# A change to a kernel

A Trainium2 kernel in Tile. Each change is traced through the code before it is run; then its result is given, and at the end why.

## The inputs

From the reference program:

~~~python
D_MODEL = 1024
BATCH = 1
SEQ = 512
DEPTH = 1
CHUNK = 64
Q_BLOCK = 128
HEAD_DIM = 64
N_HEADS_SB = 8
N_HEADS_FOX = 8
D_SB = N_HEADS_SB * HEAD_DIM
D_FOX = N_HEADS_FOX * HEAD_DIM
N_BRANCH = 2
IN_SIZES = (D_SB, D_SB, D_SB, D_SB,
            D_FOX, D_FOX, D_FOX, D_FOX,
            N_HEADS_FOX,
            N_BRANCH * D_MODEL)
D_IN = sum(IN_SIZES)
EPS = 1e-6
NEG_BIG = -1e30
N_MEM = 256
MIX_WIDTH = D_MODEL
DA_WIDTH = MIX_WIDTH // 2
CV_WIDTH = MIX_WIDTH - DA_WIDTH
DA_HEADS = 4
DA_VDIM = DA_WIDTH // DA_HEADS
DA_QKDIM = DA_VDIM // 2
ROT_DIM = DA_QKDIM // 4
ROPE_THETA = 500000.0
CV_KERNEL = 31
X_HEADS = 4
X_HEAD_DIM = D_MODEL // X_HEADS
D_FF = 2816
FFN_KERNEL = 3
Q_COLS = DA_HEADS * 2 * DA_QKDIM
K_COLS = DA_HEADS * 2 * DA_QKDIM
V_COLS = DA_HEADS * DA_VDIM
CV_COLS = 2 * CV_WIDTH
IN_COLS = Q_COLS + K_COLS + V_COLS + CV_COLS
_drawn_inputs = setup_inputs
def setup_inputs(seed=0):
    out = dict(first_inputs(seed))
    for name, value in second_inputs(seed + 1).items():
        if name != "x":
            out[name + "_2"] = value
    return out
def setup_inputs(seed=0):
    import zlib
    import numpy as np
    out = dict(_drawn_inputs(seed))
    spreads = {}
    factors = {'norm_g': 5.564,
     'b_gate': 8.0,
     'norm_mix_g_2': 3.1,
     'lam_q1_2': 8.0,
     'lam_k1_2': 2.839,
     'subln_g_2': 5.929,
     'cv_dw_b_2': 3.525,
     'cv_ln_g_2': 6.006,
     'cv_ln_b_2': 6.723,
     'norm_cross_g_2': 8.0,
     'norm_mem_g_2': 8.0,
     'norm_ffn_g_2': 3.988,
     'norm_final_g_2': 2.855}
    for name, (base, spread) in spreads.items():
        noise = np.random.default_rng([zlib.crc32(name.encode()), seed]).standard_normal(out[name].shape)
        drawn = base * np.exp(spread * noise) if base else spread * noise
        out[name] = __import__('jax').numpy.asarray(drawn.astype(out[name].dtype))
    for name, factor in factors.items():
        out[name] = (out[name] * factor).astype(out[name].dtype)
    return out
~~~

## The kernel

This version passes the check below. Parts that the changes do not touch are left out, as marked.

~~~python
from contextlib import ExitStack
import concourse.bass as bass
import concourse.tile as tile
from concourse import mybir
from concourse._compat import with_exitstack
F32 = mybir.dt.float32
F32R = mybir.dt.float32r
BF16 = mybir.dt.bfloat16
I32 = mybir.dt.int32
AF = mybir.ActivationFunctionType
ALU = mybir.AluOpType
AX = mybir.AxisListType
PSUM = bass.MemoryType.PSUM
DRAM = bass.MemoryType.DRAM
P = 128
T = 512
NT = 4
D = 1024
KD = 8
NM = 256
NF = 22
EPS = 1e-6
NEG = -1e30
LAM_INIT = 0.2
PI = 3.1415925
C2PI = (6.28125, 0.0019350051879882812, 3.019813448190689e-07)
UNITS = {}
N_UNITS = 0
def _add(name, n):
    global N_UNITS
    UNITS[name] = N_UNITS
    N_UNITS += n
for _name, _n in (
    ("shift", 8), ("scale", 8), ("mgate", 8), ("va", 4), ("za", 4), ("zb", 4), ("qa", 4), ("ka", 4),
    ("wf", 1), ("vb", 4), ("qb", 4), ("kb", 4), ("g", 16), ("osb", 4), ("ofox", 4), ("wout", 8),
    ("u2", 8), ("v2", 4), ("q2", 4), ("k2", 4), ("mk", 8), ("mv", 8), ("wo2c", 4), ("wo2a", 4), ("cq", 8), ("co", 8),
# ... lines 37 to 39 left out
VEC = {}
N_VEC = 0
def _vadd(name, n):
    global N_VEC
    VEC[name] = (N_VEC, n)
    N_VEC += n
# ... lines 46 to 52 left out
CST = {"ident": (0, 128), "freq": (128, 8), "msb": (136, 128), "mfox": (264, 128), "sel": (392, 1024)}
N_CST = 1416
START_LO = "D"
AR_BUFS = 4
B1_LO = "DP"
B2_LO = "DP"
DENSE_LO = "DP"
FFN_LO = "DP"
CONV_POOL = 7
QK_BUFS = 7
N_ZB = 3
TR_TAG = "pv"
HT_TAG = "z"
CP_BUFS = 6
END_POOL = ((1, 2, 3, 4, 5, 6), (2, 5))
END_PAIRS = (0, 2, 4, 6)
CQ_PS = "zlzlllll"
GLU_LO = "PPD"
MIX = "u0 u1 u2 u3 q0 f0 q1 f1 v1 v0 f3 b0 b1 c b3 f2 l b2"
@with_exitstack
def block_kernel(ctx, tc, wts, vec, c_row, lam_v, cst, x_t, mem_t, mem_n, pos, out):
    nc = tc.nc
    pe, act, dve, pool = nc.tensor, nc.scalar, nc.vector, nc.gpsimd
    def f32(ap):
        return ap.bitcast(F32)
    const = ctx.enter_context(tc.tile_pool(name="const", bufs=1))
    wrp = ctx.enter_context(tc.tile_pool(name="wr", bufs=3))
    whp = ctx.enter_context(tc.tile_pool(name="wh", bufs=3))
    wlp = ctx.enter_context(tc.tile_pool(name="wl", bufs=3))
    hp = ctx.enter_context(tc.tile_pool(name="h", bufs=24))
    smp = ctx.enter_context(tc.tile_pool(name="small", bufs=2))
    dramp = ctx.enter_context(tc.tile_pool(name="dram", bufs=1, space=DRAM))
    ps = ctx.enter_context(tc.tile_pool(name="ps", bufs=1, space=PSUM))
    def ps_lin(n=T):
        return ps.tile([P, n], F32, tag="lin", bufs=3, name="lin")
    def ps_z():
        return ps.tile([P, T], F32, tag="z", bufs=3, name="z")
    def ps_pv():
        return ps.tile([P, T], F32, tag="pv", bufs=1, name="pv")
    def ps_sm():
        return ps.tile([P, T], F32, tag="sm", bufs=1, name="sm")
    def htile(dt=F32R):
        return hp.tile([P, T], dt, tag="h", name="h")
    def mm(o, lhsT, rhs, start, stop):
        pe.matmul(o, lhsT=lhsT, rhs=rhs, start=start, stop=stop, skip_group_check=True)
    def load(i, n=D):
        raw = wrp.tile([P, D], F32, tag="wr", name="wr")
        nc.sync.dma_start(out=raw[:, :n], in_=wts[i, :, :n])
        return raw
    lo_on = {"D": dve, "P": pool}
    lo_seq = ["D", 0]
    def lo_engine():
        lo_seq[1] += 1
        return lo_on[lo_seq[0][lo_seq[1] % len(lo_seq[0])]]
    def split(raw, n=D):
        hi = whp.tile([P, D], F32R, tag="wh", name="wh")
        lo = wlp.tile([P, D], F32R, tag="wl", name="wl")
        act.copy(out=hi[:, :n], in_=raw[:, :n])
        lo_engine().tensor_tensor(out=lo[:, :n], in0=raw[:, :n], in1=f32(hi[:, :n]), op=ALU.subtract)
        return hi, lo
    def unit(name, j, n=D):
        return split(load(UNITS[name] + j, n), n)
    def mm3(o, wh, wl, xh, xl, start, stop):
        mm(o, wh, xh, start, False)
        mm(o, wh, xl, False, False)
        mm(o, wl, xh, False, stop)
    def lin_k(o, w, off, xs, start=True, stop=True):
        wh, wl = w
        n = len(xs)
        for j, (xh, xl) in enumerate(xs):
            c = slice(off + j * P, off + (j + 1) * P)
            mm3(o, wh[:, c], wl[:, c], xh, xl, start and j == 0, stop and j == n - 1)
    def chunk(name, c, xs, ps_=None):
        o = (ps_ or ps_lin)()
        lin_k(o, unit(name, c), 0, xs)
        return o
    def tok(name, xs, parts=(0,), ps_=None):
        banks = {p: [o(), o()] for p, o in zip(parts, ps_ or [ps_lin] * len(parts))}
        for kk in range(2):
# ... lines 132 to 143 left out
        return [banks[p] for p in parts]
    def split_sb(src, hi=None, lo=None):
        hi = htile() if hi is None else hi
        lo = htile() if lo is None else lo
        act.copy(out=hi, in_=src)
        dve.tensor_tensor(out=lo, in0=src, in1=f32(hi), op=ALU.subtract)
        return hi, lo
    def scaled_split(src, g):
        hi, lo = htile(), htile()
        act.activation(out=hi, in_=src, func=AF.Identity, scale=g)
        dve.scalar_tensor_tensor(out=lo, in0=src, scalar=g, in1=f32(hi), op0=ALU.mult, op1=ALU.subtract)
        return hi, lo
    vecs = const.tile([P, N_VEC], F32, name="vecs")
    idf = const.tile([P, P + 8], F32, name="idf")
    start = ExitStack()
    st = start.enter_context(tc.tile_pool(name="start", bufs=1))
    xt0 = st.tile([P, KD, T], F32, name="xt0")
    nc.sync.dma_start(out=vecs, in_=vec)
    nc.sync.dma_start(out=idf, in_=cst[:, :P + 8])
    def V(name, j=0, n=1):
        o = VEC[name][0] + j
        return vecs[:, o:o + n]
    def C(name):
        o, n = CST[name]
        return csts[:, o:o + n]
    ones = const.tile([P, P], F32, name="ones")
    dve.memset(ones, 1.0)
    warm = const.tile([P, 1], F32, name="warm")
# ... lines 172 to 174 left out
    identb = const.tile([P, P], BF16, name="identb")
    identr = const.tile([P, P], F32R, name="identr")
    act.copy(out=identr, in_=ident)
    msb = const.tile([P, P], BF16, name="msb")
    mfox = const.tile([P, P], BF16, name="mfox")
    def col_sums(accs):
        o = ps_sm()
        for a, acc in enumerate(accs):
            for i in range(NT):
                pe.matmul(o[:, a * NT + i:a * NT + i + 1], lhsT=acc[:, i * P:(i + 1) * P],
                          rhs=ones[:, 0:1], start=True, stop=True)
        return o[:, :len(accs) * NT]
    def rsq_v(o, v, eng=dve):
        w = o.shape[1]
        t = smp.tile([P, 16], F32, tag="rq", name="rq")[:, :w]
        act.activation(out=t, in_=v, func=AF.Sqrt)
        dve.reciprocal(out=o, in_=t)
        eng.tensor_tensor(out=t, in0=o, in1=o, op=ALU.mult)
        eng.tensor_tensor(out=t, in0=t, in1=v, op=ALU.mult)
        eng.tensor_scalar(out=t, in0=t, scalar1=-0.5, scalar2=1.5, op0=ALU.mult, op1=ALU.add)
        eng.tensor_tensor(out=o, in0=o, in1=t, op=ALU.mult)
    def rsq_bits(o, v):
        w = o.shape[1]
        y, t, g = (smp.tile([P, 16], F32, tag="rq" + n, name="rq")[:, :w] for n in "ytg")
        dve.tensor_scalar(out=y.bitcast(I32), in0=v.bitcast(I32), scalar1=1, scalar2=None,
                          op0=ALU.arith_shift_right)
        dve.tensor_scalar(out=y.bitcast(I32), in0=y.bitcast(I32), scalar1=-1, scalar2=0x5F3759DF,
                          op0=ALU.mult, op1=ALU.add)
        dve.tensor_scalar(out=g, in0=v, scalar1=-0.5, scalar2=None, op0=ALU.mult)
        for n in range(3):
            dve.tensor_tensor(out=t, in0=y, in1=y, op=ALU.mult)
            dve.tensor_tensor(out=t, in0=t, in1=g, op=ALU.mult)
            dve.scalar_tensor_tensor(out=o if n == 2 else y, in0=t, scalar=1.5, in1=y, op0=ALU.add, op1=ALU.mult)
    def rsq(o, src, n, eng=dve):
        v = smp.tile([P, 16], F32, tag="rv", name="rv")[:, :o.shape[1]]
        dve.tensor_scalar(out=v, in0=src, scalar1=1.0 / n, scalar2=EPS, op0=ALU.mult, op1=ALU.add)
        rsq_v(o, v, eng)
    def bcast_mm(col, b, nt=NT, eng=dve):
        ch = smp.tile([P, NT], F32R, tag="bch", name="bch")
        cl = smp.tile([P, NT], F32R, tag="bcl", name="bcl")
        act.copy(out=ch[:, :nt], in_=col)
        eng.tensor_tensor(out=cl[:, :nt], in0=col, in1=f32(ch[:, :nt]), op=ALU.subtract)
        for i in range(nt):
            o = b[:, i * P:(i + 1) * P]
            mm(o, ch[:, i:i + 1].to_broadcast([P, P]), identr, i == 0, False)
            mm(o, cl[:, i:i + 1].to_broadcast([P, P]), identr, False, i == nt - 1)
    def bcast(col, o, nt=NT, eng=dve):
        b = ps_sm()
        bcast_mm(col, b, nt, eng)
        act.copy(out=o, in_=b[:, :nt * P])
    def add_squares(acc, src, first, scale=1.0):
        if first:
            act.activation(out=acc, in_=src, func=AF.Square, scale=scale)
        else:
            q = smp.tile([P, T], F32, tag="sq", name="sq")
            act.activation(out=q, in_=src, func=AF.Square, scale=scale)
            pool.tensor_tensor(out=acc, in0=acc, in1=q, op=ALU.add)
    kv_d = dramp.tile([4, P, D], F32, name="kv_d")
    ma_d = dramp.tile([KD, P, T], F32, name="ma_d")
    shift = const.tile([P, KD], F32, name="shift")
    gain = const.tile([P, KD], F32, name="gain")
    mgate = const.tile([P, KD], F32, name="mgate")
    crow = st.tile([1, D], F32, name="crow")
    nc.sync.dma_start(out=crow, in_=c_row)
    cb = st.tile([P, D], F32, name="cb")
    ms = []
    mrc = st.tile([P, 2], F32, name="mrc")
    mrb = st.tile([P, NM], F32, name="mrb")
    def memory():
        mem_r = mem_t.rearrange("(k p) m -> p k m", p=P)
        msum = st.tile([P, 2], F32, name="msum")
        for j in range(2):
            raw = st.tile([P, D], F32, tag="mr", bufs=4, name="mr")
            nc.sync.dma_start(out=raw.rearrange("p (k m) -> p k m", k=4), in_=mem_r[:, 4 * j:4 * j + 4])
            for a in range(2):
                hi, lo = htile(), htile()
                src = raw[:, a * T:(a + 1) * T]
                for e in range(2):
                    k = 4 * j + 2 * a + e
                    m = slice(e * NM, (e + 1) * NM)
                    g = V("g_mem", k)
                    act.activation(out=hi[:, m], in_=src[:, m], func=AF.Identity, scale=g)
                    dve.scalar_tensor_tensor(out=lo[:, m], in0=src[:, m], scalar=g, in1=f32(hi[:, m]),
                                             op0=ALU.mult, op1=ALU.subtract)
                    ms.append((hi[:, m], lo[:, m]))
        for i in range(2):
            raw = st.tile([P, D], F32, tag="mr", bufs=4, name="mr")
            nc.sync.dma_start(out=raw, in_=mem_n[i * P:(i + 1) * P])
            act.activation(out=raw, in_=raw, func=AF.Square, accum_out=msum[:, i:i + 1])
        rsq(mrc, msum, D)
        bcast(mrc, mrb, 2)
    def mem_k(c):
        o = ps_lin()
        lin_k(o[:, :NM], unit("mk", c), 0, ms)
        q = st.tile([P, NM], F32, tag="kvo", bufs=2, name="kvo")
        dve.tensor_tensor(out=q, in0=o[:, :NM], in1=mrb, op=ALU.mult)
        nc.gpsimd.dma_start(out=kv_d[c // 4, :, (c % 4) * NM:(c % 4 + 1) * NM], in_=q)
    def mem_v(h):
        o = ps_lin()
        for kk in range(2):
            wh, wl = unit("mv", 2 * h + kk)
            for j in range(4):
                k = 4 * kk + j
                xh, xl = ms[k]
                c = slice(j * 256, (j + 1) * 256)
                for i in range(2):
                    oo = o[:, i * 256:(i + 1) * 256]
                    t = slice(i * P, (i + 1) * P)
                    mm(oo, xh[:, t], wh[:, c], k == 0 and i == 0, False)
                    mm(oo, xh[:, t], wl[:, c], False, False)
                    mm(oo, xl[:, t], wh[:, c], False, k == 7)
        for i in range(2):
            q = st.tile([P, NM], F32, tag="kvo", bufs=2, name="kvo")
            act.activation(out=q, in_=o[:, i * 256:(i + 1) * 256], func=AF.Copy, scale=mrc[:, i:i + 1])
            nc.gpsimd.dma_start(out=kv_d[2 + i, :, h * 256:(h + 1) * 256], in_=q)
    lo_seq[:] = START_LO, -1
    memory()
    for a in range(2):
        o = ps_lin()
        mm(o, ones[0:1], crow[:, a * T:(a + 1) * T], True, True)
        act.copy(out=cb[:, a * T:(a + 1) * T], in_=o)
    gain0 = st.tile([P, KD], F32, name="gain0")
    dve.scalar_tensor_tensor(out=gain0, in0=V("b_scale", 0, KD), scalar=1.0, in1=V("norm_g", 0, KD),
                             op0=ALU.add, op1=ALU.mult)
    mod = st.tile([P, 2 * KD], F32, name="mod")
    def ada(j):
        for n, name in enumerate(("shift", "scale")):
            r = st.tile([P, D], F32, tag="ar", bufs=AR_BUFS, name="ar")
            nc.sync.dma_start(out=r, in_=wts[UNITS[name] + j])
            dve.scalar_tensor_tensor(out=r, in0=r, scalar=1.0, in1=cb, op0=ALU.mult, op1=ALU.mult,
                                     accum_out=mod[:, 2 * j + n:2 * j + n + 1])
        act.activation(out=shift[:, j:j + 1], in_=mod[:, 2 * j:2 * j + 1], func=AF.Identity, bias=V("b_shift", j))
        act.activation(out=gain[:, j:j + 1], in_=mod[:, 2 * j + 1:2 * j + 2], func=AF.Identity, scale=V("norm_g", j),
                       bias=gain0[:, j:j + 1])
    def row_norm():
        cs = ps_sm()
        for k in range(KD):
            q = st.tile([P, T], F32, tag="xq", bufs=4, name="xq")
            act.activation(out=q, in_=xt0[:, k], func=AF.Square)
            for i in range(NT):
                mm(cs[:, i:i + 1], q[:, i * P:(i + 1) * P], ones[:, 0:1], k == 0 and i == 0, k == KD - 1)
        xrc = st.tile([P, NT], F32, name="xrc")
        rsq(xrc, cs[:, :NT], D)
        xrb = st.tile([P, T], F32, name="xrb")
        bcast(xrc, xrb)
        return xrb
    hs = []
    for j in range(KD):
        mem_k(j)
        if j == 0:
            for k in range(0, KD, 2):
                nc.sync.dma_start(out=xt0[:, k:k + 2], in_=x_t[k * P:(k + 2) * P].rearrange("(k p) t -> p k t", p=P))
        ada(j)
        if j == 1:
            xrb = row_norm()
        if j % 2:
            mem_v(j // 2)
    for j in range(KD):
        xk = xt0[:, j]
        dve.tensor_tensor(out=xk, in0=xk, in1=xrb, op=ALU.mult)
        act.activation(out=xk, in_=xk, func=AF.Identity, scale=gain[:, j:j + 1], bias=shift[:, j:j + 1])
        hs.append(split_sb(xk))
    csts = st.tile([P, D], F32, tag="ar", bufs=AR_BUFS, name="csts")
    nc.sync.dma_start(out=csts[:, :CST["sel"][0]], in_=cst[:, :CST["sel"][0]])
    dve.tensor_copy(out=identb, in_=ident)
    dve.tensor_copy(out=msb, in_=C("msb"))
    dve.tensor_copy(out=mfox, in_=C("mfox"))
    start.close()
    ROWS = (((0, 0),), ((1, 0), (3, 384)), ((2, 0),))
    BW = (512, 512, 256)
    COLS = (((3, 0),), ((2, 0), (0, 384)), ((1, 0),))
    E, O = slice(0, 64), slice(64, 128)
    class Lows:
        def __init__(self, ap, n=2):
            self.t, self.n = [], 0
            for j in range(n):
                le, lo = (ap.tile([P, T], F32R, name=f"kl{j}{x}") for x in "eo")
                pool.memset(f32(le[O]), 0.0)
                pool.memset(f32(lo[E]), 0.0)
                self.t.append((le, lo))
        def next(self):
            self.n += 1
            return self.t[self.n % len(self.t)]
    def qk_tiles(ap, lows, n=8):
        return [ap.tile([P, T], F32R, tag="qk", bufs=n, name="qk") for _ in range(4)] + [lows.next()]
    def q_stack(o, scale, qe, qo):
        act.activation(out=qe[E], in_=o[E], func=AF.Copy, scale=scale)
        act.activation(out=qo[O], in_=o[O], func=AF.Copy, scale=scale)
        dve.scalar_tensor_tensor(out=qe[O], in0=o[E], scalar=scale, in1=f32(qe[E]), op0=ALU.mult, op1=ALU.subtract)
        dve.scalar_tensor_tensor(out=qo[E], in0=o[O], scalar=scale, in1=f32(qo[O]), op0=ALU.mult, op1=ALU.subtract)
    def k_stack(o, ke, ko, kl):
        act.copy(out=ke[E], in_=o[E])
        act.copy(out=ko[O], in_=o[O])
        nc.sync.dma_start(out=f32(ke[O]), in_=f32(ke[E]))
        nc.sync.dma_start(out=f32(ko[E]), in_=f32(ko[O]))
        dve.tensor_tensor(out=kl[0][E], in0=o[E], in1=f32(ke[E]), op=ALU.subtract)
        dve.tensor_tensor(out=kl[1][O], in0=o[O], in1=f32(ko[O]), op=ALU.subtract)
    def row_scores(zz, i, odd, qkt, mask, first, extra=None):
        qe, qo, ke, ko, kl = qkt
        q, k = (qo, ko) if odd else (qe, ke)
        t = slice(i * P, (i + 1) * P)
        mm(zz, q[:, t], k[:, i * P:], first, False)
        mm(zz, q[:, t], kl[odd][:, i * P:], False, False)
        if extra is not None:
            sel, f = extra
            mm(zz, sel, f[:, i * P:], False, False)
        mm(zz[:, :P], identb, mask, False, True)
    def transposed(pt, ap, ps_=ps_z):
        out_ = {}
        where = {i: (b, o) for b, parts in enumerate(ROWS) for i, o in parts}
        for b, parts in enumerate(COLS):
# ... lines 386 to 391 left out
            hi = ap.tile([P, BW[b]], F32R, tag=f"th{b}", bufs=1, name="th")
            lo = ap.tile([P, BW[b]], F32R, tag=f"tl{b}", bufs=1, name="tl")
# ... lines 394 to 398 left out
    def p_tiles(ap):
        return [ap.tile([P, BW[b]], F32, tag=f"p{b}", bufs=2, name="p") for b in range(3)]
    b1 = ExitStack()
    b1p = b1.enter_context(tc.tile_pool(name="b1", bufs=1))
    gp = b1.enter_context(tc.tile_pool(name="gp", bufs=1))
    selr = gp.tile([P, 8, P], F32R, name="selr")
    sels = wrp.tile([P, D], F32, tag="wr", name="wr")
# ... lines 406 to 408 left out
    ap = at_st.enter_context(tc.tile_pool(name="att", bufs=1))
    lows = Lows(ap)
    mixed = [ps_lin, ps_z]
    def ps_mixed():
        return mixed.pop()()
    def values(name, first=False):
        v = ap.tile([P, NT, 4, 4, 64], F32R, tag="v", name="v")
# ... lines 416 to 428 left out
    def silu(name, c):
        o = chunk(name, c, hs)
        t = ap.tile([P, T], F32, tag="zs", bufs=4, name="zs")
        act.activation(out=t, in_=o, func=AF.Sigmoid)
        dve.tensor_tensor(out=t, in0=o, in1=t, op=ALU.mult)
        return t
    def qk(qn, kn, c):
        qe, qo, ke, ko, kl = qkt = qk_tiles(ap, lows)
        q_stack(chunk(qn, c, hs), 0.125, qe, qo)
        k_stack(chunk(kn, c, hs), ke, ko, kl)
        return qkt
    def head_out(v, p, odd, tt, zs):
        pv = ps_pv()
        for c in (3, 2, 1, 0):
            w = (c + 1) * P
            vs = v[:, c, p, 2 * odd:2 * odd + 2].rearrange("p a d -> p (a d)")
            mm(pv[:, :w], vs, tt[c][0], c == 3, False)
            mm(pv[:, :w], vs, tt[c][1], False, c == 0)
        r, x = (O, E) if odd else (E, O)
        y = ap.tile([P, T], F32, tag="y", bufs=2, name="y")
        act.copy(out=y[r], in_=pv[x])
        dve.tensor_tensor(out=y[r], in0=pv[r], in1=y[r], op=ALU.add)
        pool.tensor_tensor(out=zs[r], in0=zs[r], in1=y[r], op=ALU.mult)
    def stick_head(qkt, v, p, odd, zs):
        pt = p_tiles(ap)
        for b, parts in enumerate(ROWS):
# ... lines 455 to 458 left out
            om = ap.tile([P, T], F32, tag="om", bufs=2, name="om")
# ... lines 460 to 481 left out
    lamt = smp.tile([P, T], F32, tag="sq", name="lamt")
# ... lines 483 to 486 left out
    lams = smp.tile([P, 2], F32, tag="nm2", bufs=4, name="lams")
    dve.tensor_reduce(out=lams, in_=lw, axis=AX.X, op=ALU.add)
    act.activation(out=lams, in_=lams, func=AF.Exp)
    nlam = const.tile([P, 1], F32, name="nlam")
# ... lines 491 to 495 left out
    ft = gp.tile([P, T], F32, tag="f", bufs=3, name="ft")
    fm = gp.tile([P, T], F32, tag="f", bufs=3, name="fm")
    nF = gp.tile([P, T], F32R, name="nF")
# ... lines 499 to 506 left out
    fh = gp.tile([P, T], F32R, tag="f", bufs=3, name="fh")
    act.copy(out=fh, in_=fm)
# ... lines 509 to 511 left out
    def gate_chunk(c):
        o = chunk("g", c, hs)
        t = gp.tile([P, T], F32, tag="gt", bufs=8, name="gt")
        act.activation(out=t, in_=o, func=AF.Sigmoid, bias=V("b_gate", c))
        return t
    g0 = []
    def gate_ada(q):
        acc = gp.tile([P, 256], F32, tag="acc", bufs=2, name="acc")
# ... lines 520 to 532 left out
    def first_branch(j):
        w = unit("osb", j)
        for b in range(2):
            o = ps_lin()
            lin_k(o, w, b * 512, ya)
            c = 2 * j + b
            dve.tensor_tensor(out=g0[c], in0=o, in1=g0[c], op=ALU.mult)
            nc.sync.dma_start(out=ma_d[c], in_=g0[c])
    def fox_head(qkt, v, p, odd, zs):
        pt = p_tiles(ap)
        for b, parts in enumerate(ROWS):
# ... lines 544 to 547 left out
            for i, o in parts:
                zz = z[:, o:o + T - i * P]
                pp = pt[b][:, o:o + T - i * P]
                nm = smp.tile([P, 1], F32, tag="nm", bufs=4, name="nm")
                dve.reduce_max(out=nm, in_=zz, axis=AX.X, negate=True)
                sm = smp.tile([P, 1], F32, tag="smc", bufs=4, name="smc")
# ... lines 554 to 576 left out
    xr_st = ctx.enter_context(tc.tile_pool(name="xres", bufs=1, side="right"))
    xr = xr_st.tile([P, KD, T], F32, name="xr")
# ... lines 579 to 582 left out
    for j in range(4):
        w = unit("ofox", j)
        for b in range(2):
# ... lines 586 to 588 left out
            ma = gp.tile([P, T], F32, tag="f", bufs=3, name="ma")
# ... lines 590 to 593 left out
    gfm = const.tile([P, KD], F32, name="gfm")
    dve.tensor_tensor(out=gfm, in0=V("final_g", 0, KD), in1=V("g_mix", 0, KD), op=ALU.mult)
    nacc = xr_st.tile([P, 2, T], F32, name="nacc")
# ... lines 597 to 605 left out
    r1c = const.tile([P, NT], F32, name="r1c")
    r12c = const.tile([P, NT], F32, name="r12c")
    rb = xr_st.tile([P, 2, T], F32, name="rb")
    cs = col_sums([nacc[:, 0], nacc[:, 1]])
    t4 = const.tile([P, NT], F32, name="t4")
    t5 = const.tile([P, NT], F32, name="t5")
# ... lines 612 to 621 left out
    b2 = ExitStack()
    b2p = b2.enter_context(tc.tile_pool(name="b2", bufs=1))
    lo_seq[:] = B2_LO, -1
    PADW = T + 30
    cps = {}
    def glu(c):
        cp = b2p.tile([P, PADW], F32, tag="cp", bufs=CP_BUFS, name="cp")
        pool.memset(cp[:, T:], 0.0)
        oa = chunk("u2", c, us)
        ob = chunk("u2", 4 + c, us)
        sg = b2p.tile([P, T], F32, tag="cpr", bufs=2, name="sg")
        dve.tensor_tensor(out=cp[:, :T], in0=oa, in1=rb[:, 0], op=ALU.mult)
        dve.tensor_tensor(out=sg, in0=ob, in1=rb[:, 0], op=ALU.mult)
        act.activation(out=sg, in_=sg, func=AF.Sigmoid)
        pool.tensor_tensor(out=cp[:, :T], in0=cp[:, :T], in1=sg, op=ALU.mult)
        cps[c] = cp
    posi = b2p.tile([P, NT], I32, name="posi")
    nc.sync.dma_start(out=posi, in_=pos)
    posf = b2p.tile([P, NT], F32, name="posf")
    dve.tensor_copy(out=posf, in_=posi)
    ang = b2p.tile([P, NT, 8], F32, name="ang")
    rk = b2p.tile([P, NT, 8], F32, name="rk")
    rkh = b2p.tile([P, NT, 8], F32, name="rkh")
    cosb = b2p.tile([P, NT, 8], F32, name="cosb")
    sinb = b2p.tile([P, NT, 8], F32, name="sinb")
    for i in range(NT):
        dve.tensor_scalar(out=ang[:, i], in0=freq, scalar1=posf[:, i:i + 1], scalar2=None, op0=ALU.mult)
    MAGIC = 12582912.0
    def ts(o, i, a, op):
        dve.tensor_scalar(out=o, in0=i, scalar1=a, scalar2=None, op0=op)
# ... lines 652 to 665 left out
    sg8 = b2p.tile([P, 1], F32, name="sg8")
    dve.tensor_scalar(out=sg8, in0=V("subln"), scalar1=1.0 - LAM_INIT, scalar2=None, op0=ALU.mult)
    def rotated(name, half):
        res = []
        for tp, o in enumerate(tok(name, us, (half,))[0]):
# ... lines 671 to 678 left out
            ra, rb_, rc, rd = (smp.tile([P, 2, 4, 8], F32, tag="ro" + x, bufs=1, name="ro") for x in "abcd")
# ... lines 680 to 687 left out
    def head_t(qs, a):
        z = {"z": ps_z, "lin": ps_lin, "pv": ps_pv}[HT_TAG]()
        for i in range(NT):
            pe.transpose(z[:, i * P:(i + 1) * P], qs[i // 2][:, i % 2, a * P:(a + 1) * P], ident)
        return z
    v2h = b2p.tile([P, NT, T], F32R, name="v2h")
    v2l = b2p.tile([P, NT, T], F32R, name="v2l")
    def values2(half):
        for tp, o in enumerate(tok("v2", us, (half,))[0]):
            for a in range(2):
                i = 2 * tp + a
                oo = o[:, a * 256:(a + 1) * 256]
                s = (slice(None), i, slice(half * 256, half * 256 + 256))
                act.activation(out=v2h[s], in_=oo, func=AF.Copy, scale=r12c[:, i:i + 1])
                dve.scalar_tensor_tensor(out=v2l[s], in0=oo, scalar=r12c[:, i:i + 1], in1=f32(v2h[s]),
                                         op0=ALU.mult, op1=ALU.subtract)
    lows2 = Lows(b2p, 1)
    def diff_front(h, qs, ks):
        qe, qo, ke, ko, kl = qkt = qk_tiles(b2p, lows2, QK_BUFS)
        q_stack(head_t(qs, h % 2), 0.125, qe, qo)
        k_stack(head_t(ks, h % 2), ke, ko, kl)
        pt, pq = ([b2p.tile([P, BW[b]], F32, tag=f"p{b}", bufs=4, name="p") for b in range(3)] for _ in range(2))
        s0 = smp.tile([P, NT], F32, tag="s0", name="s0")
        for b, parts in enumerate(ROWS):
# ... lines 712 to 715 left out
            for i, o in parts:
                n = slice(o, o + T - i * P)
                nm = smp.tile([P, 2], F32, tag="nm2", bufs=4, name="nm2")
                s_ = smp.tile([P, 1], F32, tag="smc", bufs=4, name="smc")
# ... lines 720 to 728 left out
    def diff_back(h, pt, s0):
        tt = transposed(pt, b2p, {"z": ps_z, "lin": ps_lin, "pv": ps_pv}[TR_TAG])
        pv = ps_pv()
        for c in (3, 2, 1, 0):
            hc = slice(h * P, (h + 1) * P)
            mm3(pv[:, :(c + 1) * P], v2h[:, c, hc], v2l[:, c, hc], tt[c][0], tt[c][1], c == 3, c == 0)
        ah = b2p.tile([P, T], F32, tag="at", bufs=2, name="ah")
        aq = smp.tile([P, T], F32, tag="sq", name="aq")
        act.copy(out=ah, in_=pv)
        act.activation(out=aq, in_=pv, func=AF.Square)
        dve.scalar_tensor_tensor(out=s0, in0=s0, scalar=EPS, in1=s0, op0=ALU.mult, op1=ALU.mult)
        dve.scalar_tensor_tensor(out=s0, in0=col_sums([aq]), scalar=1.0 / P, in1=s0, op0=ALU.mult, op1=ALU.add)
        rsq_bits(s0, s0)
        ar = smp.tile([P, T], F32, tag="sq", name="ar")
        bcast(s0, ar)
        dve.tensor_tensor(out=ah, in0=ah, in1=ar, op=ALU.mult)
        return scaled_split(ah, sg8)
    cacc, csum = [], []
    def conv():
        for c in range(4):
            cp = cps[c]
            def tap(j):
                return cp[:, 30 - j:30 - j + T], V("cv_w", c * 31 + j)
            ca = b2p.tile([P, PADW], F32, tag="cp", bufs=CP_BUFS, name="ca")[:, :T]
            x_, w_ = tap(0)
            dve.tensor_scalar(out=ca, in0=x_, scalar1=w_, scalar2=V("cv_b", c), op0=ALU.mult, op1=ALU.add)
            cb_ = (rb[:, 1], nacc[:, 0])[c % 2]
            for j in range(1, 1 + CONV_POOL):
                x_, w_ = tap(j)
                if j == 1:
                    act.activation(out=cb_, in_=x_, func=AF.Copy, scale=w_)
                else:
                    pr = b2p.tile([P, T], F32, tag="cpr", bufs=2, name="cpr")
                    act.activation(out=pr, in_=x_, func=AF.Copy, scale=w_)
                    pool.tensor_tensor(out=cb_, in0=cb_, in1=pr, op=ALU.add)
            for j in range(1 + CONV_POOL, 31):
                x_, w_ = tap(j)
                dve.scalar_tensor_tensor(out=ca, in0=x_, scalar=w_, in1=ca, op0=ALU.mult, op1=ALU.add)
            dve.tensor_tensor(out=ca, in0=ca, in1=cb_, op=ALU.add)
            cacc.append(ca)
            if c == 1:
                csum.append(nacc[:, 1])
                pool.tensor_tensor(out=csum[0], in0=cacc[0], in1=ca, op=ALU.add)
            elif c == 2:
                pool.tensor_tensor(out=csum[0], in0=csum[0], in1=ca, op=ALU.add)
    y2c = []
    def layer_norm():
        lmean = ps_lin()
        pe.matmul(lmean, lhsT=ones, rhs=csum[0], start=True, stop=False)
        pe.matmul(lmean, lhsT=ones, rhs=cacc[3], start=False, stop=True)
        lvar = ps_lin()
        for c in range(4):
            dve.scalar_tensor_tensor(out=cacc[c], in0=lmean, scalar=-1.0 / T, in1=cacc[c], op0=ALU.mult, op1=ALU.add)
            q = b2p.tile([P, T], F32, tag="cpr", bufs=2, name="cpr")
            act.activation(out=q, in_=cacc[c], func=AF.Square)
            if c % 2 == 0:
                qa = q
                continue
            pool.tensor_tensor(out=qa, in0=qa, in1=q, op=ALU.add)
            for i in range(NT):
                mm(lvar[:, i:i + 1], qa[:, i * P:(i + 1) * P], ones[:, 0:1], c == 1 and i == 0, c == 3)
        muc = b2p.tile([P, NT], F32, name="muc")
        rsq(muc, lvar[:, :NT], T)
        lr = ps_lin()
        bcast_mm(muc, lr)
        for c in range(4):
            dve.tensor_tensor(out=cacc[c], in0=cacc[c], in1=lr, op=ALU.mult)
            act.activation(out=cacc[c], in_=cacc[c], func=AF.Silu, scale=V("ln_g", c), bias=V("ln_b", c))
            y2c.append(split_sb(cacc[c]))
    qk_of, fronts, heads = {}, {}, {}
    for step in MIX.split():
# ... lines 800 to 813 left out
        elif step[0] == "c":
            conv()
        elif step[0] == "l":
            layer_norm()
    y2a = [heads[h] for h in range(4)]
# ... lines 819 to 840 left out
    b3 = ExitStack()
    b3p = b3.enter_context(tc.tile_pool(name="b3", bufs=1))
    kvs = []
    for i in range(4):
        raw = wrp.tile([P, D], F32, tag="wr", name="wr")
        nc.sync.dma_start(out=raw, in_=kv_d[i])
        hi = b3p.tile([P, D], F32R, name=f"kvh{i}")
        lo = b3p.tile([P, D], F32R, name=f"kvl{i}")
        act.copy(out=hi, in_=raw)
# ... lines 850 to 852 left out
    def cross_q(h):
        qh = []
        for a in range(2):
            o = chunk("cq", 2 * h + a, us, CQ_PS[2 * h + a] == "z" and ps_z)
            qf = b3p.tile([P, T], F32, tag="qf", bufs=2, name="qf")
            dve.scalar_tensor_tensor(out=qf, in0=o, scalar=1.0 / 16.0, in1=rb[:, 0], op0=ALU.mult, op1=ALU.mult)
            hi, lo = (b3p.tile([P, T], F32R, tag="cq", bufs=8, name="cq") for _ in range(2))
            qh.append(split_sb(qf, hi=hi, lo=lo))
        return qh
    def cross_head(h, qh):
        pt = b3p.tile([P, NT, NM], F32, tag="pt", bufs=2, name="pt")
        for tp in range(2):
# ... lines 865 to 874 left out
            nm = smp.tile([P, 2], F32, tag="nm2", bufs=4, name="nm2")
            z3 = z.rearrange("p (a b) -> p a b", a=2)
            dve.reduce_max(out=nm, in_=z3, axis=AX.X, negate=True)
            sm = smp.tile([P, 2], F32, tag="sm2", bufs=4, name="sm2")
# ... lines 879 to 886 left out
        for j in range(2):
# ... lines 888 to 890 left out
            hi = b3p.tile([P, T], F32R, tag="pth", bufs=3, name="pth")
            lo = b3p.tile([P, T], F32R, tag="ptl", bufs=3, name="ptl")
# ... lines 893 to 917 left out
    b4p = b4.enter_context(tc.tile_pool(name="b4", bufs=1))
    zs = []
    lo_seq[:] = FFN_LO, -1
    def ztile(i):
        if i < 4:
            return htile()
        return b4p.tile([P, T], F32R, tag="zz", bufs=2 * (NF - 4), name="zz")
    def conv3(c):
        o = chunk("up", c, us)
        up = b4p.tile([P, T + 2], F32, tag="up", bufs=2, name="up")
        pool.memset(up[:, T:], 0.0)
        dve.tensor_tensor(out=up[:, :T], in0=o, in1=rb[:, 0], op=ALU.mult)
        r = b4p.tile([P, T], F32, tag="cv", bufs=3, name="cv")
        act.activation(out=r, in_=up[:, 2:], func=AF.Copy, scale=V("ffn_w", c * 3))
        for j in (1, 2):
            dve.scalar_tensor_tensor(out=r, in0=up[:, 2 - j:2 - j + T], scalar=V("ffn_w", c * 3 + j), in1=r,
                                     op0=ALU.mult, op1=ALU.add)
        return r
# ... lines 936 to 941 left out
        zs.append(split_sb(a, hi=hi, lo=lo))
# ... lines 943 to 954 left out
    H = T // 2
    for half in range(2):
# ... lines 957 to 962 left out
        q = smp.tile([P, T], F32, tag="sq", name="sq")[:, :H]
        act.activation(out=q, in_=xc, func=AF.Square)
        cs = ps_sm()
# ... lines 966 to 973 left out
        act.copy(out=rbt, in_=b[:, :H])
# ... lines 975 to 986 left out
def _layout(i):
    import numpy as np
    def cols(w):
        k, n = w.shape
        return w.reshape(k // P, P, n // P, P).transpose(2, 1, 0, 3).reshape(n // P, P, k)
    def halves(w):
        n = w.shape[1]
        return w.reshape(2, 4, P, n // 256, 256).transpose(3, 0, 2, 1, 4).reshape(n // 128, P, D)
    w_in, w_in2, ada, ckv = i["w_in"][0], i["w_in_2"][0], i["w_ada"][0], i["w_ckv_2"][0]
    pc = {}
# ... lines 997 to 1004 left out
        pc[n] = halves(w) if n[0] == "v" else cols(w)
# ... lines 1006 to 1009 left out
        pc[n] = w.reshape(4, 2, P, 512).transpose(0, 2, 1, 3).reshape(4, P, D)
    pc["wout"] = cols(i["w_out"][0])
    pc["u2"] = cols(w_in2[:, 1536:])
    for j, n in enumerate(["q2", "k2", "v2"]):
        pc[n] = halves(w_in2[:, j * 512:(j + 1) * 512])
    pc["cq"] = cols(i["w_cq_2"][0])
    pc["co"] = cols(i["w_co_2"][0])
# ... lines 1017 to 1023 left out
    wts = np.zeros((N_UNITS, P, D), np.float32)
    for n, w in pc.items():
        wts[UNITS[n]:UNITS[n] + len(w)] = w
    vec = np.zeros((P, N_VEC), np.float32)
    def put(name, v):
        o, n = VEC[name]
        vec[:, o:o + n] = v.reshape(n, P).T
# ... lines 1031 to 1054 left out
    cst = np.zeros((P, N_CST), np.float32)
# ... lines 1056 to 1062 left out
    return {
        "wts": wts, "vec": vec, "c_row": i["c"], "lam": np.ascontiguousarray(lam), "cst": cst,
        "x_t": np.ascontiguousarray(i["x"][0, ::-1].T),
        "mem_t": np.ascontiguousarray(i["mem_2"][0].T),
        "mem_n": i["mem_2"][0],
        "pos": np.ascontiguousarray(i["positions_2"][0, ::-1].reshape(NT, P).T),
    }
def _build(arrays):
    import concourse.bacc as _bacc
    nc = _bacc.Bacc("TRN2", target_bir_lowering=False, num_devices=1)
    ins, args = {}, []
    for name, a in arrays.items():
        ins[f"in_{name}"] = a
        args.append(nc.dram_tensor(f"in_{name}", a.shape, mybir.dt.from_np(a.dtype), kind="ExternalInput").ap())
    args.append(nc.dram_tensor("out_0", (D, T), F32, kind="ExternalOutput").ap())
    with tile.TileContext(nc, schedule_with_timeline_sim=True) as tc:
        block_kernel(tc, *args)
    return nc, ins
def kernel(**inputs):
    import numpy as np
    from concourse.bass_utils import run_bass_kernel_spmd as _run
    nc, ins = _build(_layout({k: np.asarray(v) for k, v in inputs.items()}))
    r = _run(nc, [ins], core_ids=[0])
    return np.ascontiguousarray(r.results[0]["out_0"].T[::-1])[None]
~~~

## The check

Each version is built for the chip and then run in the instruction-level simulator with its race detector on. The run must end, and the outputs must be finite and agree with the reference within bounds. A version can fail by a data race, a semaphore race, a deadlock, NaN or inf, wrong values, a read of memory that it has not written, or a refusal by the build. The simulator fills memory that was never written with NaN and refuses most reads of bytes that still belong to an earlier tile. Tile gives a tile its slot at its first write; tiles of one tag take their slots in the order in which the code first writes them, while other ready work may be reordered; a deadlock over slots is found when the kernel is built.

## Change 1, to the kernel above

~~~diff
--- before.py
+++ after.py
@@ -24,6 +24,7 @@
 LAM_INIT = 0.2
 PI = 3.1415925
 C2PI = (6.28125, 0.0019350051879882812, 3.019813448190689e-07)
+CV_UNITS = 2
 UNITS = {}
 N_UNITS = 0
 def _add(name, n):
@@ -33,7 +34,7 @@
 for _name, _n in (
     ("shift", 8), ("scale", 8), ("mgate", 8), ("va", 4), ("za", 4), ("zb", 4), ("qa", 4), ("ka", 4),
     ("wf", 1), ("vb", 4), ("qb", 4), ("kb", 4), ("g", 16), ("osb", 4), ("ofox", 4), ("wout", 8),
-    ("u2", 8), ("v2", 4), ("q2", 4), ("k2", 4), ("mk", 8), ("mv", 8), ("wo2c", 4), ("wo2a", 4), ("cq", 8), ("co", 8),
+    ("u2", 8), ("cd", 4 * CV_UNITS), ("v2", 4), ("q2", 4), ("k2", 4), ("mk", 8), ("mv", 8), ("wo2c", 4), ("wo2a", 4), ("cq", 8), ("co", 8),
     ("up", 44), ("down", 24),
 ):
     _add(_name, _n)
@@ -52,14 +53,17 @@
     _vadd(_name, _n)
 CST = {"ident": (0, 128), "freq": (128, 8), "msb": (136, 128), "mfox": (264, 128), "sel": (392, 1024)}
 N_CST = 1416
-START_LO = "D"
-AR_BUFS = 4
+START_LO = "DP"
+AR_BUFS = 8
 B1_LO = "DP"
 B2_LO = "DP"
+SPIN = (6, 8)
+FRONT = ("k0 k1 n o0 o1 x0 k2 o2 x2 k3 o3 x4 x6 v0 a0 k4 o4 a1 k5 o5 r v1 a2 k6 o6 a3 k7 o7 h0 h1 a4 v2 h2 a5 a6 v3 "
+         "h3 h4 a7 h5 h6 h7")
 DENSE_LO = "DP"
 FFN_LO = "DP"
 CONV_POOL = 7
-QK_BUFS = 7
+QK_BUFS = 6
 N_ZB = 3
 TR_TAG = "pv"
 HT_TAG = "z"
@@ -68,9 +72,9 @@
 END_PAIRS = (0, 2, 4, 6)
 CQ_PS = "zlzlllll"
 GLU_LO = "PPD"
-MIX = "u0 u1 u2 u3 q0 f0 q1 f1 v1 v0 f3 b0 b1 c b3 f2 l b2"
+MIX = "u0 q0 f0 c0 u1 q1 f1 c1 v1 v0 u2 f3 b0 c2 u3 b1 c3 b3 f2 l b2"
 @with_exitstack
-def block_kernel(ctx, tc, wts, vec, c_row, lam_v, cst, x_t, mem_t, mem_n, pos, out):
+def block_kernel(ctx, tc, wts, vec, c_row, lam_v, cst, x_t, mem_t, pos, out):
     nc = tc.nc
     pe, act, dve, pool = nc.tensor, nc.scalar, nc.vector, nc.gpsimd
     def f32(ap):
@@ -86,9 +90,9 @@
     def ps_lin(n=T):
         return ps.tile([P, n], F32, tag="lin", bufs=3, name="lin")
     def ps_z():
-        return ps.tile([P, T], F32, tag="z", bufs=3, name="z")
+        return psz.tile([P, T], F32, tag="z", bufs=3, name="z")
     def ps_pv():
-        return ps.tile([P, T], F32, tag="pv", bufs=1, name="pv")
+        return psz.tile([P, T], F32, tag="pv", bufs=1, name="pv")
     def ps_sm():
         return ps.tile([P, T], F32, tag="sm", bufs=1, name="sm")
     def htile(dt=F32R):
@@ -177,8 +181,8 @@
     act.copy(out=identr, in_=ident)
     msb = const.tile([P, P], BF16, name="msb")
     mfox = const.tile([P, P], BF16, name="mfox")
-    def col_sums(accs):
-        o = ps_sm()
+    def col_sums(accs, ps_=None):
+        o = (ps_ or ps_sm)()
         for a, acc in enumerate(accs):
             for i in range(NT):
                 pe.matmul(o[:, a * NT + i:a * NT + i + 1], lhsT=acc[:, i * P:(i + 1) * P],
@@ -218,8 +222,8 @@
             o = b[:, i * P:(i + 1) * P]
             mm(o, ch[:, i:i + 1].to_broadcast([P, P]), identr, i == 0, False)
             mm(o, cl[:, i:i + 1].to_broadcast([P, P]), identr, False, i == nt - 1)
-    def bcast(col, o, nt=NT, eng=dve):
-        b = ps_sm()
+    def bcast(col, o, nt=NT, eng=dve, ps_=None):
+        b = (ps_ or ps_sm)()
         bcast_mm(col, b, nt, eng)
         act.copy(out=o, in_=b[:, :nt * P])
     def add_squares(acc, src, first, scale=1.0):
@@ -234,18 +238,27 @@
     shift = const.tile([P, KD], F32, name="shift")
     gain = const.tile([P, KD], F32, name="gain")
     mgate = const.tile([P, KD], F32, name="mgate")
+    stp = start.enter_context(tc.tile_pool(name="stp", bufs=1, space=PSUM))
+    cb = stp.tile([P, D], F32, name="cb")
+    xrb = stp.tile([P, T], F32, name="xrb")
+    idle = stp.tile([P, T], F32, name="idle")
+    zeros = st.tile([P, T], BF16, name="zeros")
+    pool.memset(zeros, 0.0)
+    def spin(n):
+        for _ in range(n):
+            pe.matmul(idle, lhsT=zeros[:, :P], rhs=zeros, start=True, stop=True, skip_group_check=True)
     crow = st.tile([1, D], F32, name="crow")
     nc.sync.dma_start(out=crow, in_=c_row)
-    cb = st.tile([P, D], F32, name="cb")
-    ms = []
+    spin(SPIN[0])
+    ms, raws = [], []
     mrc = st.tile([P, 2], F32, name="mrc")
     mrb = st.tile([P, NM], F32, name="mrb")
     def memory():
         mem_r = mem_t.rearrange("(k p) m -> p k m", p=P)
-        msum = st.tile([P, 2], F32, name="msum")
         for j in range(2):
-            raw = st.tile([P, D], F32, tag="mr", bufs=4, name="mr")
+            raw = st.tile([P, D], F32, name="mr")
             nc.sync.dma_start(out=raw.rearrange("p (k m) -> p k m", k=4), in_=mem_r[:, 4 * j:4 * j + 4])
+            raws.append(raw)
             for a in range(2):
                 hi, lo = htile(), htile()
                 src = raw[:, a * T:(a + 1) * T]
@@ -257,16 +270,24 @@
                     dve.scalar_tensor_tensor(out=lo[:, m], in0=src[:, m], scalar=g, in1=f32(hi[:, m]),
                                              op0=ALU.mult, op1=ALU.subtract)
                     ms.append((hi[:, m], lo[:, m]))
+    def memory_norm():
+        for raw in raws:
+            act.activation(out=raw, in_=raw, func=AF.Square)
+        s = raws[0]
+        pool.tensor_tensor(out=s, in0=s, in1=raws[1], op=ALU.add)
+        pool.tensor_tensor(out=s[:, :T], in0=s[:, :T], in1=s[:, T:], op=ALU.add)
+        pool.tensor_tensor(out=s[:, :NM], in0=s[:, :NM], in1=s[:, NM:T], op=ALU.add)
+        o = ps_sm()
         for i in range(2):
-            raw = st.tile([P, D], F32, tag="mr", bufs=4, name="mr")
-            nc.sync.dma_start(out=raw, in_=mem_n[i * P:(i + 1) * P])
-            act.activation(out=raw, in_=raw, func=AF.Square, accum_out=msum[:, i:i + 1])
-        rsq(mrc, msum, D)
+            mm(o[:, i:i + 1], s[:, i * P:(i + 1) * P], ones[:, 0:1], True, True)
+        rsq(mrc, o[:, :2], D)
         bcast(mrc, mrb, 2)
     def mem_k(c):
         o = ps_lin()
         lin_k(o[:, :NM], unit("mk", c), 0, ms)
-        q = st.tile([P, NM], F32, tag="kvo", bufs=2, name="kvo")
+        return o
+    def mem_k_out(c, o):
+        q = st.tile([P, NM], F32, tag="kvo", bufs=4, name="kvo")
         dve.tensor_tensor(out=q, in0=o[:, :NM], in1=mrb, op=ALU.mult)
         nc.gpsimd.dma_start(out=kv_d[c // 4, :, (c % 4) * NM:(c % 4 + 1) * NM], in_=q)
     def mem_v(h):
@@ -284,19 +305,19 @@
                     mm(oo, xh[:, t], wl[:, c], False, False)
                     mm(oo, xl[:, t], wh[:, c], False, k == 7)
         for i in range(2):
-            q = st.tile([P, NM], F32, tag="kvo", bufs=2, name="kvo")
+            q = st.tile([P, NM], F32, tag="kvo", bufs=4, name="kvo")
             act.activation(out=q, in_=o[:, i * 256:(i + 1) * 256], func=AF.Copy, scale=mrc[:, i:i + 1])
             nc.gpsimd.dma_start(out=kv_d[2 + i, :, h * 256:(h + 1) * 256], in_=q)
     lo_seq[:] = START_LO, -1
     memory()
     for a in range(2):
-        o = ps_lin()
-        mm(o, ones[0:1], crow[:, a * T:(a + 1) * T], True, True)
-        act.copy(out=cb[:, a * T:(a + 1) * T], in_=o)
+        mm(cb[:, a * T:(a + 1) * T], ones[0:1], crow[:, a * T:(a + 1) * T], True, True)
+    spin(SPIN[1])
     gain0 = st.tile([P, KD], F32, name="gain0")
     dve.scalar_tensor_tensor(out=gain0, in0=V("b_scale", 0, KD), scalar=1.0, in1=V("norm_g", 0, KD),
                              op0=ALU.add, op1=ALU.mult)
     mod = st.tile([P, 2 * KD], F32, name="mod")
+    xacc = st.tile([P, T], F32, name="xacc")
     def ada(j):
         for n, name in enumerate(("shift", "scale")):
             r = st.tile([P, D], F32, tag="ar", bufs=AR_BUFS, name="ar")
@@ -306,40 +327,50 @@
         act.activation(out=shift[:, j:j + 1], in_=mod[:, 2 * j:2 * j + 1], func=AF.Identity, bias=V("b_shift", j))
         act.activation(out=gain[:, j:j + 1], in_=mod[:, 2 * j + 1:2 * j + 2], func=AF.Identity, scale=V("norm_g", j),
                        bias=gain0[:, j:j + 1])
+    def load_x(k):
+        nc.sync.dma_start(out=xt0[:, k:k + 2], in_=x_t[k * P:(k + 2) * P].rearrange("(k p) t -> p k t", p=P))
+        for i in (k, k + 1):
+            if i == 0:
+                act.activation(out=xacc, in_=xt0[:, 0], func=AF.Square)
+                continue
+            q = st.tile([P, T], F32, tag="xq", bufs=3, name="xq")
+            act.activation(out=q, in_=xt0[:, i], func=AF.Square)
+            pool.tensor_tensor(out=xacc, in0=xacc, in1=q, op=ALU.add)
     def row_norm():
-        cs = ps_sm()
-        for k in range(KD):
-            q = st.tile([P, T], F32, tag="xq", bufs=4, name="xq")
-            act.activation(out=q, in_=xt0[:, k], func=AF.Square)
-            for i in range(NT):
-                mm(cs[:, i:i + 1], q[:, i * P:(i + 1) * P], ones[:, 0:1], k == 0 and i == 0, k == KD - 1)
         xrc = st.tile([P, NT], F32, name="xrc")
-        rsq(xrc, cs[:, :NT], D)
-        xrb = st.tile([P, T], F32, name="xrb")
-        bcast(xrc, xrb)
-        return xrb
-    hs = []
-    for j in range(KD):
-        mem_k(j)
-        if j == 0:
-            for k in range(0, KD, 2):
-                nc.sync.dma_start(out=xt0[:, k:k + 2], in_=x_t[k * P:(k + 2) * P].rearrange("(k p) t -> p k t", p=P))
-        ada(j)
-        if j == 1:
-            xrb = row_norm()
-        if j % 2:
-            mem_v(j // 2)
-    for j in range(KD):
+        rsq(xrc, col_sums([xacc]), D)
+        bcast_mm(xrc, xrb)
+    def token_h(j):
         xk = xt0[:, j]
         dve.tensor_tensor(out=xk, in0=xk, in1=xrb, op=ALU.mult)
         act.activation(out=xk, in_=xk, func=AF.Identity, scale=gain[:, j:j + 1], bias=shift[:, j:j + 1])
         hs.append(split_sb(xk))
+    hs, ko = [], {}
+    for step in FRONT.split():
+        n = int(step[1:] or 0)
+        if step[0] == "k":
+            ko[n] = mem_k(n)
+        elif step[0] == "o":
+            mem_k_out(n, ko.pop(n))
+        elif step[0] == "v":
+            mem_v(n)
+        elif step[0] == "x":
+            load_x(n)
+        elif step[0] == "a":
+            ada(n)
+        elif step[0] == "h":
+            token_h(n)
+        elif step[0] == "n":
+            memory_norm()
+        elif step[0] == "r":
+            row_norm()
     csts = st.tile([P, D], F32, tag="ar", bufs=AR_BUFS, name="csts")
     nc.sync.dma_start(out=csts[:, :CST["sel"][0]], in_=cst[:, :CST["sel"][0]])
     dve.tensor_copy(out=identb, in_=ident)
     dve.tensor_copy(out=msb, in_=C("msb"))
     dve.tensor_copy(out=mfox, in_=C("mfox"))
     start.close()
+    psz = ctx.enter_context(tc.tile_pool(name="psz", bufs=1, space=PSUM))
     ROWS = (((0, 0),), ((1, 0), (3, 384)), ((2, 0),))
     BW = (512, 512, 256)
     COLS = (((3, 0),), ((2, 0), (0, 384)), ((1, 0),))
@@ -737,40 +768,45 @@
         act.copy(out=ah, in_=pv)
         act.activation(out=aq, in_=pv, func=AF.Square)
         dve.scalar_tensor_tensor(out=s0, in0=s0, scalar=EPS, in1=s0, op0=ALU.mult, op1=ALU.mult)
-        dve.scalar_tensor_tensor(out=s0, in0=col_sums([aq]), scalar=1.0 / P, in1=s0, op0=ALU.mult, op1=ALU.add)
+        dve.scalar_tensor_tensor(out=s0, in0=col_sums([aq], ps_lin), scalar=1.0 / P, in1=s0, op0=ALU.mult, op1=ALU.add)
         rsq_bits(s0, s0)
         ar = smp.tile([P, T], F32, tag="sq", name="ar")
-        bcast(s0, ar)
+        bcast(s0, ar, ps_=ps_lin)
         dve.tensor_tensor(out=ah, in0=ah, in1=ar, op=ALU.mult)
         return scaled_split(ah, sg8)
     cacc, csum = [], []
-    def conv():
-        for c in range(4):
-            cp = cps[c]
-            def tap(j):
-                return cp[:, 30 - j:30 - j + T], V("cv_w", c * 31 + j)
-            ca = b2p.tile([P, PADW], F32, tag="cp", bufs=CP_BUFS, name="ca")[:, :T]
-            x_, w_ = tap(0)
-            dve.tensor_scalar(out=ca, in0=x_, scalar1=w_, scalar2=V("cv_b", c), op0=ALU.mult, op1=ALU.add)
-            cb_ = (rb[:, 1], nacc[:, 0])[c % 2]
-            for j in range(1, 1 + CONV_POOL):
-                x_, w_ = tap(j)
-                if j == 1:
-                    act.activation(out=cb_, in_=x_, func=AF.Copy, scale=w_)
-                else:
-                    pr = b2p.tile([P, T], F32, tag="cpr", bufs=2, name="cpr")
-                    act.activation(out=pr, in_=x_, func=AF.Copy, scale=w_)
-                    pool.tensor_tensor(out=cb_, in0=cb_, in1=pr, op=ALU.add)
-            for j in range(1 + CONV_POOL, 31):
-                x_, w_ = tap(j)
-                dve.scalar_tensor_tensor(out=ca, in0=x_, scalar=w_, in1=ca, op0=ALU.mult, op1=ALU.add)
-            dve.tensor_tensor(out=ca, in0=ca, in1=cb_, op=ALU.add)
-            cacc.append(ca)
-            if c == 1:
-                csum.append(nacc[:, 1])
-                pool.tensor_tensor(out=csum[0], in0=cacc[0], in1=ca, op=ALU.add)
-            elif c == 2:
-                pool.tensor_tensor(out=csum[0], in0=csum[0], in1=ca, op=ALU.add)
+    NPE = 8 * CV_UNITS
+    def conv(c):
+        cp = cps[c]
+        def tap(j):
+            return cp[:, 30 - j:30 - j + T], V("cv_w", c * 31 + j)
+        xh, xl = (b2p.tile([P, PADW], F32R, tag=t, bufs=1, name=t) for t in ("cph", "cpl"))
+        split_sb(cp, xh, xl)
+        cz = ps_sm()
+        for g in range(CV_UNITS):
+            lin_k(cz, unit("cd", CV_UNITS * c + g), 0,
+                  [(xh[:, 30 - j:30 - j + T], xl[:, 30 - j:30 - j + T]) for j in range(8 * g, 8 * g + 8)],
+                  start=g == 0, stop=g == CV_UNITS - 1)
+        cb_ = (rb[:, 1], nacc[:, 0])[c % 2]
+        for j in range(31 - CONV_POOL, 31):
+            x_, w_ = tap(j)
+            if j == 31 - CONV_POOL:
+                act.activation(out=cb_, in_=x_, func=AF.Identity, scale=w_, bias=V("cv_b", c))
+            else:
+                pr = b2p.tile([P, T], F32, tag="cpr", bufs=2, name="cpr")
+                act.activation(out=pr, in_=x_, func=AF.Copy, scale=w_)
+                pool.tensor_tensor(out=cb_, in0=cb_, in1=pr, op=ALU.add)
+        for j in range(NPE, 31 - CONV_POOL):
+            x_, w_ = tap(j)
+            dve.scalar_tensor_tensor(out=cz, in0=x_, scalar=w_, in1=cz, op0=ALU.mult, op1=ALU.add)
+        ca = b2p.tile([P, PADW], F32, tag="cp", bufs=CP_BUFS, name="ca")[:, :T]
+        dve.tensor_tensor(out=ca, in0=cz, in1=cb_, op=ALU.add)
+        cacc.append(ca)
+        if c == 1:
+            csum.append(nacc[:, 1])
+            pool.tensor_tensor(out=csum[0], in0=cacc[0], in1=ca, op=ALU.add)
+        elif c == 2:
+            pool.tensor_tensor(out=csum[0], in0=csum[0], in1=ca, op=ALU.add)
     y2c = []
     def layer_norm():
         lmean = ps_lin()
@@ -812,7 +848,7 @@
         elif step[0] == "b":
             heads[n] = diff_back(*fronts[n])
         elif step[0] == "c":
-            conv()
+            conv(n)
         elif step[0] == "l":
             layer_norm()
     y2a = [heads[h] for h in range(4)]
@@ -1010,6 +1046,11 @@
         pc[n] = w.reshape(4, 2, P, 512).transpose(0, 2, 1, 3).reshape(4, P, D)
     pc["wout"] = cols(i["w_out"][0])
     pc["u2"] = cols(w_in2[:, 1536:])
+    cd = np.zeros((4, CV_UNITS, P, 8, P), np.float32)
+    w = i["cv_dw_w_2"][0].reshape(31, 4, P)
+    for k in range(8 * CV_UNITS):
+        cd[:, k // 8, np.arange(P), k % 8, np.arange(P)] = w[k]
+    pc["cd"] = cd.reshape(-1, P, D)
     for j, n in enumerate(["q2", "k2", "v2"]):
         pc[n] = halves(w_in2[:, j * 512:(j + 1) * 512])
     pc["cq"] = cols(i["w_cq_2"][0])
@@ -1064,7 +1105,6 @@
         "wts": wts, "vec": vec, "c_row": i["c"], "lam": np.ascontiguousarray(lam), "cst": cst,
         "x_t": np.ascontiguousarray(i["x"][0, ::-1].T),
         "mem_t": np.ascontiguousarray(i["mem_2"][0].T),
-        "mem_n": i["mem_2"][0],
         "pos": np.ascontiguousarray(i["positions_2"][0, ::-1].reshape(NT, P).T),
     }
 def _build(arrays):
~~~

### Trace

1. Hunks in order.
 - `CV_UNITS = 2`, and `("cd", 4 * CV_UNITS)`: 8 more weight units.
 - Constants: `START_LO`, `AR_BUFS` 4 to 8, `SPIN`, `FRONT`, `QK_BUFS` 7 to 6, `MIX` interleaving c0..c3.
 - `ps_z`, `ps_pv` move from pool `ps` to a later pool `psz`; `mem_n` leaves the arguments.
 - `col_sums`, `bcast` take an optional PSUM source.
 - New PSUM pool `stp`: `cb` [P,1024], `xrb`, `idle`; `zeros` and `spin`.
 - `memory()`: the tag `mr` with `bufs=4` becomes `st.tile([P, D], F32, name="mr")`; tiles are kept in `raws`; the norm moves to `memory_norm()`.
 - `mem_k` split in two; `kvo` bufs 2 to 4.
 - `load_x`, `row_norm`, `token_h` and a `FRONT` driver replace the start loops.
 - `diff_back` uses `ps_lin` for two small results.
 - `conv(c)`: 16 taps on the tensor engine into an `sm` bank, 8 on VectorE, 7 on ScalarE with GpSimd.
 - `_layout`: diagonal `cd` blocks; `mem_n` dropped.

2. PSUM budget. In the start phase, `lin` has 3 banks, `sm` 1, `cb` 2 (4096 bytes), `xrb` 1 and `idle` 1, which is 8. After `start.close()`, `psz` has `z` 3 and `pv` 1 beside 4, again 8. No `ps_z` or `ps_pv` call is printed before `psz` is bound; the closures look it up when called. The eight banks fit.

3. `cb` in PSUM. Who writes it first? `mm(cb[:, a * T:(a + 1) * T], ...)` for a = 0 and 1, each into its own bank. `ada` reads all 1024 columns as `in1`, with `r` in SBUF, so there is one PSUM tensor input. The Trainium skill says an instruction may read several PSUM banks on TRN2, and VectorE may take at most one tensor from PSUM. Legal.

4. `spin`. `zeros` is set by `pool.memset` before the first matmul; both operands are bf16, N is 512, and the output is one bank that nobody reads. It produces no value used elsewhere.

5. The `mr` tiles in `memory()`. The pool is `tc.tile_pool(name="start", bufs=1)`, and the call now carries neither a tag nor a buffer count. A tile without a tag or an `offset=` takes its name as the tag, and tiles of one tag share that tag's slots. Trip j = 0 makes a tile "mr", trip j = 1 makes another "mr". Question: do these two tiles share one slot? The tag is the same, and the pool gives that tag one slot of 4096 bytes. Elsewhere in the kernel, loop tiles meant to live together get separate names (`name=f"kvh{i}"`, `name=f"kl{j}{x}"`) or an explicit `tag` with `bufs`. So there is one slot for two tiles.

6. Lifetimes of those two tiles. Tile A (j = 0) is written by its DMA, read by the scalings into `hi` and `lo`, and appended to `raws`. Tile B (j = 1) gets its slot at its first write, the DMA of `mem_r[:, 4:8]`. That needs A to be released, and A's release depends on all of A's accessors. Which is the last? `memory_norm` runs `act.activation(out=raw, in_=raw, func=AF.Square)` on A, then `pool.tensor_tensor(out=s, in0=s, in1=raws[1], op=ALU.add)` with `s = raws[0]`, then two folds and the matmuls that read `s`.

7. Can that last use happen before B is written? The add reads `raws[1]`, which is B, so it must follow B's square, which follows B's DMA. B's DMA waits for A's release, and A's release waits for that add. The cycle is B DMA, A release, add, B DMA. Reordering cannot break it, because every edge is a true data or slot dependency. In the earlier code each raw had one of four slots, and no instruction read two of them. Here one instruction needs both A and B live, with one slot between them.

8. Would a stale read arise instead? B is not granted A's bytes while A has accessors pending, so no instruction gets far enough to read foreign data. The stall is found at slot allocation when the kernel is built.

9. `memory_norm` arithmetic, had it two slots: a raw holds 4 blocks of 256 tokens; adding the two raws, then 512 columns, then 256, sums eight blocks per partition, and the ones column sums partitions. `rsq(mrc, o[:, :2], D)` matches the former per-token mean. The second `start=True` clears bits, not the data of column 0. Values agree.

10. `FRONT`. The sequence begins k0, k1, n, o0, o1: two `lin` banks are held out of three while `n` uses `sm`. `v0` reads `mrc` after `n`. `r` comes after x0, x2, x4 and x6, so `xacc` covers eight blocks. h3 follows a3, h4 follows a4, h5 and h6 follow their gains, and h7 follows a7. `ko.pop(n)` always follows `k`. All eight `k`, `o`, `a`, `h` steps and four `v` steps occur.

11. `h` tiles: `memory` takes 2·2·2 = 8, `token_h` 16, which makes the 24 of `hp`. This closes.

12. `conv(c)`. `cps[c]` exists at each `c` step, since u0 precedes c0 through u3 preceding c3. `xh` and `xl` come from all 542 columns of `cp`: `cp[:, T:]` is memset and `cp[:, :T]` written by `glu`. Slices reach column 30 + 512 = 542. Taps are 0..15 on the tensor engine, 16..23 on VectorE, 24..30 on ScalarE: 31 in all, with the bias once. The in-place VectorE writes to `cz` are 4-byte with one PSUM input. Who reads `cz` last? The add into `ca`.

13. `cp` slots (6): the order is cp0, ca0, cp1, ca1, cp2, ca2, cp3, ca3. The seventh reuses cp0 after c0, the eighth cp1 after c1. No wait reaches forward. `QK_BUFS` 6 serves one head of four and half the next; parts of `diff_front` are left out, but its printed lines let the first head's tiles be released before the next head's keys.

14. `cd`: adjacent index arrays give a (4,128) target for `w[k]`, a diagonal for each tap. `lin_k` takes `w[:, j*P:(j+1)*P]` for j = 0..7, matching `k % 8`.

15. Weighing. The slot cycle of steps 5 to 7 holds on every schedule and is met at build, ahead of any numeric result. The remaining doubt is only whether an explicit name acts as the tag, which the tag rule and the kernel's naming habit both support. The forecast is a deadlock over the single `mr` slot.

Verdict before the run: it deadlocks (chance of passing: 8 in 100).

### Result

The version deadlocked.

~~~text
DeadlockException: Deadlock detected!
Tile mr_132 (needed by I-133, InstDMACopy from kernel.py::260) is waiting for a slot of tag 'mr' (without tag= or offset=, a tile's tag is its name) of pool 'start' (bufs=1); all of that tag's slots are held by mr_118.
Tile wr_425 (needed by I-426, InstDMACopy from kernel.py::104) is waiting for a slot of tag 'wr' (without tag= or offset=, a tile's tag is its name) of pool 'wr' (bufs=3); all of that tag's slots are held by wr_302, wr_350, wr_380.
Tile wh_304 (needed by I-306, InstTensorCopy from kernel.py::114) is waiting for a slot of tag 'wh' (without tag= or offset=, a tile's tag is its name) of pool 'wh' (bufs=3); all of that tag's slots are held by wh_163, wh_194, wh_263.
If the tiles on a line above must be live at the same time, raise bufs= for their tag or give some of them another tag.
  line 1124, in kernel: nc, ins = _build(_layout({k: np.asarray(v) for k, v in inputs.items()}))
  line 1118, in _build: with tile.TileContext(nc, schedule_with_timeline_sim=True) as tc:
~~~

## Trying a fix

Steps 5 to 7 found this fault. The message's first line matches them: mr_132 is the second tile, needed by the copy I-133, and mr_118 is the first, holding tag 'mr' of pool 'start' (bufs=1). While one instruction reads both tiles, a repair must supply a second slot.

~~~diff
--- before.py
+++ after.py
@@ -257,5 +257,5 @@
         mem_r = mem_t.rearrange("(k p) m -> p k m", p=P)
         for j in range(2):
-            raw = st.tile([P, D], F32, name="mr")
+            raw = st.tile([P, D], F32, tag="mr", bufs=2, name="mr")
             nc.sync.dma_start(out=raw.rearrange("p (k m) -> p k m", k=4), in_=mem_r[:, 4 * j:4 * j + 4])
             raws.append(raw)
~~~

Two tiles are made under the tag and both now get a slot, so the second copy no longer waits for the add that reads it. The weight tiles on the other two lines should then move, because the mem_k matmuls need all eight entries of ms. The cost is 4096 bytes per partition more in the start pool, beside eight ar slots, while the kernel before had four mr slots. A space shortage or a hidden second fault remains possible, but less likely. Chance of passing: 87 in 100.

The patched version passed the check.

The run confirms that two slots end the wait and that the `start` pool still fits; the patched version was not run on a chip. The patch cures the fault for the check. It adds no ordering and gives up no part of the change, at the cost of one more slot of 4096 bytes per partition. Distinct names, such as `name=f"mr{j}"`, would also separate the tiles. Neither `CV_UNITS` nor the new `MIX` was tested alone.

## Why change 1 failed

The rule that decides the case is printed in the message: without `tag=` or `offset=`, a tile's tag is its name, so the loop's two tiles share the one slot that `bufs=1` gives. A tile that an instruction reads together with another needs a slot of its own. Before the change, `tag="mr", bufs=4` gave each of the four staging tiles a slot, and each was read alone.

On a chip. The build stops while the instructions are being ordered, so no program exists and nothing reaches a chip.

The trace in hindsight. Steps 5 to 7 decided it and hold. Step 12's taps recount correctly (16 + 8 + 7 = 31), and step 13's slot order follows from `MIX`, with each `ca` first written at the end of its own `conv` step. The result settles the doubt of step 15: without `tag=` or `offset=`, a tile's name is its tag. Step 13 rested partly on left-out lines of `diff_front`; the patched version passed with `QK_BUFS` at 6, so no deadlock over slots was hidden there.

To carry over. When a change drops `tag=` and `bufs=` from a tile made in a loop and keeps the tiles in a list, count the slots its name gets from the pool, and check whether any use of an earlier tile must come after the first write of a later one, as it must for an instruction that reads two of them together.
